# A change to a kernel

A Trainium2 kernel in raw Bass. Each change is traced through the code before it is run; then its result is given, and at the end why.

## The inputs

From the reference program:

~~~python
D_MODEL = 1024
BATCH = 1
SEQ = 512
DEPTH = 1
CHUNK = 64
Q_BLOCK = 128
EPS = 1e-6
NEG_INF = -1e30
MLA_HEADS = 8
MLA_Q_RANK = 384
MLA_KV_RANK = 256
MLA_NOPE_DIM = 64
MLA_ROPE_DIM = 32
MLA_V_DIM = 64
ROPE_BASE = 10000.0
SWA_Q_HEADS = 16
SWA_KV_HEADS = 2
SWA_GROUP = SWA_Q_HEADS // SWA_KV_HEADS
SWA_HEAD_DIM = 64
SWA_WINDOW = 128
SWA_WINDOW_CHUNKS = SWA_WINDOW // CHUNK
REL_BUCKETS = 32
REL_MAX_DIST = 128
D_FF = 2816
N_BRANCHES = 2
IN_SIZES = (MLA_Q_RANK, MLA_KV_RANK, MLA_ROPE_DIM,
            SWA_Q_HEADS * SWA_HEAD_DIM, SWA_KV_HEADS * SWA_HEAD_DIM, SWA_KV_HEADS * SWA_HEAD_DIM)
D_IN = sum(IN_SIZES)
IN_SPLIT_POINTS = tuple(int(s) for s in np.cumsum(IN_SIZES)[:-1])
MLA_OUT = MLA_HEADS * MLA_V_DIM
SWA_OUT = SWA_Q_HEADS * SWA_HEAD_DIM
kernel_name = "chunk_causal_hybrid_mla_swa_block"
_drawn_inputs = setup_inputs
def setup_inputs(seed: int = 0) -> dict:
    key = jax.random.key(seed)
    ks = jax.random.split(key, 24)
    def dense(k, fan_in, fan_out):
        return jax.random.normal(k, (DEPTH, fan_in, fan_out), jnp.float32) * fan_in ** -0.5
    def gain(k, dim):
        return 1.0 + 0.01 * jax.random.normal(k, (DEPTH, dim), jnp.float32)
    return {
        "x": jax.random.normal(ks[0], (BATCH, SEQ, D_MODEL), jnp.float32),
        "ffn1_norm": gain(ks[1], D_MODEL),
        "ffn1_w1": dense(ks[2], D_MODEL, D_FF),
        "ffn1_w3": dense(ks[3], D_MODEL, D_FF),
        "ffn1_w2": dense(ks[4], D_FF, D_MODEL),
        "mix_norm": gain(ks[5], D_MODEL),
        "w_in": dense(ks[6], D_MODEL, D_IN),
        "mla_q_norm": gain(ks[7], MLA_Q_RANK),
        "mla_w_uq": dense(ks[8], MLA_Q_RANK, MLA_HEADS * (MLA_NOPE_DIM + MLA_ROPE_DIM)),
        "mla_kv_norm": gain(ks[9], MLA_KV_RANK),
        "mla_w_ukv": dense(ks[10], MLA_KV_RANK, MLA_HEADS * (MLA_NOPE_DIM + MLA_V_DIM)),
        "rel_table": 0.5 * jax.random.normal(ks[11], (REL_BUCKETS, SWA_Q_HEADS), jnp.float32),
        "swa_sinks": 0.5 * jax.random.normal(ks[12], (DEPTH, SWA_Q_HEADS), jnp.float32),
        "w_gate": dense(ks[13], D_MODEL, N_BRANCHES * D_MODEL),
        "w_o_mla": dense(ks[14], MLA_OUT, D_MODEL),
        "w_o_swa": dense(ks[15], SWA_OUT, D_MODEL),
        "w_out": dense(ks[16], D_MODEL, D_MODEL),
        "ffn2_norm": gain(ks[17], D_MODEL),
        "ffn2_w1": dense(ks[18], D_MODEL, D_FF),
        "ffn2_w3": dense(ks[19], D_MODEL, D_FF),
        "ffn2_w2": dense(ks[20], D_FF, D_MODEL),
        "final_norm": 1.0 + 0.01 * jax.random.normal(ks[21], (D_MODEL,), jnp.float32),
    }
def setup_inputs(seed=0):
    import zlib
    import numpy as np
    out = dict(_drawn_inputs(seed))
    spreads = {}
    factors = {'ffn1_norm': 8.0,
     'mix_norm': 8.0,
     'mla_q_norm': 22.916,
     'mla_kv_norm': 25.453,
     'swa_sinks': 8.0,
     'ffn2_norm': 47.033,
     'final_norm': 30.078,
     'rel_table': 3.924}
    for name, (base, spread) in spreads.items():
        noise = np.random.default_rng([zlib.crc32(name.encode()), seed]).standard_normal(out[name].shape)
        drawn = base * np.exp(spread * noise) if base else spread * noise
        out[name] = __import__('jax').numpy.asarray(drawn.astype(out[name].dtype))
    for name, factor in factors.items():
        out[name] = (out[name] * factor).astype(out[name].dtype)
    return out
~~~

## The kernel

This version passes the check below. Parts that the changes do not touch are left out, as marked.

~~~python
import concourse.bass as bass
from concourse import mybir
from contextlib import ExitStack
import numpy as np
D, S, FF = 1024, 512, 2816
P = 128
KD = D // P
EPS = 1e-6
CHUNK = 64
NC = S // CHUNK
TT = S // P
NEG = -1e30
QR, KVR, ROPE, NOPE, VD = 384, 256, 32, 64, 64
# ... lines 14 to 17 left out
BAND = 2 * CHUNK
NDIST = BAND + CHUNK - 1
PARTS = (8, 8, 6)
UNIT = 8 * P
LINE = 4 * S
STAGED, SPLIT = 4, 2
U_KS, U_VS, U_QS, U_FILL, U_OA, U_OB, U_OUT, U_MIX = 0, 1, 2, 10, 36, 40, 48, 56
G_QS, G_FILL, G_OA, G_OB, G_OUT, G_MIX = 2, 10, 49, 57, 65, 73
FFN_UNITS = 2 * sum(PARTS) + KD * len(PARTS)
MIX_U = MIX_G = FFN_UNITS
FFN2_U, FFN2_G = MIX_U + U_MIX, MIX_G + G_MIX
UNITS = FFN2_U + FFN_UNITS
LAST_F = PARTS[-1]
LAST_U, LAST_G = UNITS - KD, FFN2_G + FFN_UNITS - KD
HALF = S // 2
ROW_TILES, ROW_COLS = HALF // P, D // 2
# ... lines 34 to 45 left out
def fillers():
    plan = [halves("latent", 0) + [("latent", 1, 0)],
# ... lines 48 to 52 left out
            [("newton", 0, "kv"), ("scale", 0, "kv"), ("gate", 0, 1), ("round", 0, "kv"), ("latent", 4, 0)],
# ... lines 54 to 69 left out
    total, spent, at = sum(cost[p[0]] for p in todo), 0, 0
    for n in range(steps):
        plan.append([])
        while at < len(todo) and (spent + cost[todo[at][0]] / 2) * steps < total * (n + 1):
# ... lines 74 to 82 left out
def group_of(kind, t, part):
    if kind in ("latent", "gate"):
        return (kind, t) if part == 1 else None
    return (kind, part) if kind in ("sum", "kpe") else (kind, t) if kind in ("uk", "uv", "uq") else None
def numbers():
    pieces = [p for slot in fillers() for p in slot] + halves("gate", 2 * KD - 1)
    units, groups, ends = {}, {}, {}
    for piece in pieces:
        group, unit = group_of(*piece), unit_of(*piece[:2])
        if group:
            groups[group] = G_FILL + len(groups)
        if unit:
            units.setdefault(unit, U_FILL + len(units))
            ends[units[unit]] = piece, (groups[group] + 1 if group else None)
# ... lines 97 to 112 left out
def used_up(kind, t, part):
    unit = UNIT_AT.get(unit_of(kind, t))
    return unit if unit is not None and LAST_PIECE[unit][0] == (kind, t, part) else None
# ... lines 116 to 118 left out
def trunk_layer(nc, x_t, gains, final_row, ffn1_w1, ffn1_w3, ffn1_w2, ffn2_w1, ffn2_w3, ffn2_w2, w_in, w_kpe, w_uk,
# ... lines 120 to 124 left out
    with ExitStack() as ctx:
        def sb(name, shape, dt=f32, scope=ctx, align=32):
            return scope.enter_context(nc.sbuf_tensor(name, shape, dt, align_bytes=align))
        def sem(name):
            return ctx.enter_context(nc.semaphore(name))
# ... lines 130 to 135 left out
        idn = sb("idn", [P, P])
# ... lines 137 to 152 left out
        sq = sb("sq", [P, 2, S])
# ... lines 154 to 157 left out
        with ExitStack() as ffn:
            h_hi = sb("h_hi", [P, max(PARTS), S], f32r, ffn, align=LINE)
            h_lo = sb("h_lo", [P, max(PARTS), S], f32r, ffn, align=LINE)
            a_rms = sb("a_rms", [P, 2, S], f32, ffn)
            silu = sb("silu", [P, 2, S], f32, ffn)
            hid = sb("hid", [P, 2, S], f32, ffn)
            hot = sb("hot", [BUCKETS, NDIST], f32, ffn)
            rel = sb("rel", [BUCKETS, SH], f32, ffn)
            rel_rows = sb("rel_rows", [SH, NDIST], f32, ffn)
            end_hi = sb("end_hi", [P, KD, LAST_F * P], f32r, ffn, align=LINE)
# ... lines 168 to 176 stand in the diff
            lat_half = sb("lat_half", [P, S], f32, r)
            lat_hi = sb("lat_hi", [P, 5, S], f32r, r, align=LINE)
            lat_lo = sb("lat_lo", [P, 5, S], f32r, r, align=LINE)
        with ExitStack() as r:
            summed = sb("summed", [P, 2 * KD + 1, S], f32r, r, align=LINE)
        gates = sb("gates", [P, 2 * KD + 1, S], f32, mix)
# ... lines 183 to 202 left out
        bank = [ctx.enter_context(nc.psum_tensor(f"bank{b}", [P, S], f32)) for b in range(8)]
        O_BANK, S_BANK, T_BANK, RMS_BANK = 2, 4, 6, 6
# ... lines 205 to 210 left out
        def group_bank(n):
            return bank[(n + (BANK_TURN if n >= MIX_G + G_OA else 0)) % 4]
# ... lines 213 to 243 left out
        om_hi_done, om_ready = sem("om_hi_done"), sem("om_ready")
        head_hi_done, head_ready = sem("head_hi_done"), sem("head_ready")
        gate_tanh = sem("gate_tanh")
        sum_made, sum_hi_done, sum_ready = sem("sum_made"), sem("sum_hi_done"), sem("sum_ready")
        end_hi_done, end_lo_done = sem("end_hi_done"), sem("end_lo_done")
        end_ready, end_read, end_sq, end_acc, end_clear = (
# ... lines 250 to 256 stand in the diff
        NORM_TILES = (KD, KD, KVR // P, QR // P, KD)
        NORM_X1, NORM_MIX, NORM_KV, NORM_Q, NORM_X2 = range(5)
        sq_base = [sum(NORM_TILES[:n]) for n in range(6)]
        norm_width = (D, D, KVR, QR, D)
        summed_at = {NORM_X1: (ss_ready, 1), NORM_MIX: (ss_ready, 2), NORM_KV: (grp_ready, MIX_G + GROUP_AT["sum", "kv"] + 1),
                     NORM_Q: (grp_ready, MIX_G + GROUP_AT["sum", "q"] + 1), NORM_X2: (ss_ready, 3)}
# ... lines 263 to 266 left out
        EPS_PART = EPS * D / P
# ... lines 268 to 275 left out
        def loop(eng, n, body, first=0, last=0):
            for i in range(first):
                body(i)
            if n - last - first == 1:
                body(first)
            elif n - last > first:
                with eng.Fori(first, n - last) as i:
                    body(i)
            for i in range(n - last, n):
# ... lines 285 to 303 left out
        out_cols = out[0].rearrange("(k p c) -> k p c", k=KD, p=P)
        out_rows = out[1].rearrange("(t p d) -> t p d", t=ROW_TILES, p=P)
        y_rows = [v[:, :, :].rearrange("p a b -> p (a b)") for v in (a_rms, silu)]
        gain_row = bias[:, :, :, :].rearrange("p a b c -> p (a b c)")
        PIECE = D // 4
        def piece_cols(piece):
# ... lines 310 to 315 stand in the diff
        first_sq = [v[:, n, :] for v in (sq, a_rms, silu, hid) for n in range(2)]
        def first_cols(n):
            return slice(FIRST[n][0] * P, FIRST[n][1] * P)
        def first_split(u, n):
            return slice(u * UNIT + FIRST[n][0] * P, u * UNIT + FIRST[n][1] * P)
        def first_load(eng, u, n):
# ... lines 322 to 327 left out
        def _(sp):
# ... lines 329 to 352 left out
            def first_loads():
# ... lines 354 to 366 left out
                for to, of in ((one, ones), (idn, ident)):
# ... lines 368 to 412 left out
            sp.dma_start(gain_row, final_row.to_broadcast([P, D])).then_inc(row_in, 16)
# ... lines 414 to 417 left out
            for first, end in SENT:
                sp.wait_ge(out_made, end)
                sp.dma_start(out_cols[first:end].rearrange("k p c -> p k c"), x[:, first:end, 0:HALF])\
                    .then_inc(out_sent, 16)
            for j in range(ROW_TILES):
                for piece in range(2):
                    sp.wait_ge(row_made, 2 * j + piece + 1)
                    sp.dma_start(out_rows[j, :, piece_cols(piece)], y_rows[j][:, piece_cols(piece)])\
                        .then_inc(out_sent, 16)
            sp.wait_ge(out_sent, 16 * (len(SENT) + 3 * ROW_TILES))
        @block.gpsimd
        def _(pool):
# ... lines 430 to 435 left out
            def add_square(n, t, i=0):
# ... lines 437 to 440 left out
                pool.tensor_tensor(acc[:, n % 2, :], acc[:, n % 2, :], sq[:, s % 2, :], ALU.add)\
# ... lines 442 to 446 left out
            def ffn_program(fb, n, bring=None):
                if n is None:
                    pool.memset(acc_end[:, :], EPS_PART).then_inc(end_clear, 1)
                for p, nf in enumerate(PARTS):
# ... lines 451 to 484 left out
            def filler(kind, t, part):
                rope_rows = slice(NOPE, P)
                if kind == "latent" and part == 1:
                    n, first = (NORM_KV, 0) if t < 2 else (NORM_Q, 2)
# ... lines 489 to 517 left out
            for k in range(KD):
# ... lines 519 to 521 left out
                pool.tensor_tensor(acc_end[:, :], acc_end[:, :], sq_end[:, k % 2, :], ALU.add).then_inc(end_acc, 1)
        @block.scalar
        def _(act):
# ... lines 525 to 535 left out
            def square(n, src, t, i=0):
                s = sq_base[n] + t
                nc.scalar.activation(sq[:, s % 2, :], src, ACT.Square).then_inc(sq_done, 1)
            def square_free(n, t, i=0):
                wait_past(act, acc_done, sq_base[n] + t - 1 + 4 * i)
            def scale_hi(layer, t, i=0):
                k = 4 * i + t
                nc.scalar.activation(xg_hi[:, k, :], x[:, k, :], ACT.Copy,
                                     scale=gain[:, layer * KD + k, :]).then_inc(xg_hi_done, 1)
            def up_tile(u, g, f, j, i):
                split_hi(u + SPLIT, i)
                act.wait_ge(grp_read, g + 1 + 4 * i)
                nc.scalar.activation(silu[:, j, :], a_rms[:, j, :], ACT.Tanh, scale=0.5).then_inc(tanh_done, 1)
                split_hi(u + 1 + SPLIT, i)
                act.wait_ge(grp_read, g + 2 + 4 * i)
                nc.scalar.activation(h_hi[:, 2 * i + j, :], hid[:, j, :], ACT.Copy).then_inc(h_hi_done, 1)
# ... lines 552 to 569 left out
            def x_norm_root(n, ahead=()):
# ... lines 571 to 574 left out
                nc.scalar.activation(rms[:, :], bank[RMS_BANK][:, :], ACT.Ln, scale=1.0 / D).then_inc(x_log, 1)
                act.wait_ge(x_log, X_NORMS.index(n) + 1)
                nc.scalar.activation(rms[:, :], rms[:, :], ACT.Exp, scale=-0.5).then_inc(x_root, 1)
            def ffn_program(u, g, fb, of, n, layer):
                for p, nf in enumerate(PARTS):
# ... lines 580 to 582 left out
                    if p == 0:
# ... lines 584 to 589 left out
                        for j in range(2):
# ... lines 591 to 596 left out
                            nc.scalar.activation(h_hi[:, j, :], hid[:, j, :], ACT.Copy).then_inc(h_hi_done, 1)
# ... lines 598 to 625 left out
            for k in range(KD):
                if k == 1:
                    split_hi(2)
                nc.scalar.activation(first_sq[k], x[:, k, :], ACT.Square).then_inc(sq_done, 1)
# ... lines 630 to 632 left out
            def exponentials(n):
# ... lines 634 to 643 left out
                else:
                    i = m_step(n)[1]
                    keys = query_keys(i)
                    nc.scalar.activation(probs[:, n % 2, 0:keys], b[:, 0:keys], ACT.Exp, bias=nmax[:, n % 2, 0:1],
                                         scale=q_scale[:, i:i + 1], accum_out=den[:, n % 2, 0:1]).then_inc(exp_done, 1)
# ... lines 649 to 675 left out
            def filler(kind, t, part):
                if kind == "latent" and part == 1:
                    n, first = (NORM_KV, 0) if t < 2 else (NORM_Q, 2)
                    act.wait_ge(grp_read, g + GROUP_AT["latent", t] + 1)
                    square_free(n, t - first)
                    square(n, lat[:, t, :], t - first)
                    if t >= 2:
                        nc.scalar.activation(lat_hi[:, t, :], lat[:, t, :], ACT.Copy, scale=gain[:, 4 * KD + t, :])\
                            .then_inc(q_hi_done, 1)
                elif kind == "root" and part == "kv":
                    act.wait_ge(grp_read, g + GROUP_AT["sum", "kv"] + 1)
                    nc.scalar.activation(lat_root, lat_half[:, :], ACT.Ln, scale=-2.0).then_inc(lat_log, 1)
                    act.wait_ge(lat_log, 1)
                    nc.scalar.activation(lat_root, lat_root, ACT.Exp, scale=-0.5).then_inc(lat_rooted, 1)
                elif kind == "split":
                    split_hi(u + UNIT_AT[part, t])
# ... lines 692 to 699 left out
                elif kind == "round":
                    act.wait_ge(lat_scaled, 1)
                    for k in LATENT[part][1]:
# ... lines 703 to 725 left out
                elif kind == "tanh" or kind == "gate" and part == 1 and t >= EARLY_GATES:
                    act.wait_ge(grp_read, g + GROUP_AT["gate", t] + 1)
                    nc.scalar.activation(gate_at(t), gate_at(t), ACT.Tanh, scale=0.5).then_inc(gate_tanh, 1)
            def split_next(pieces):
                for piece in pieces:
                    if used_up(*piece) is not None and used_up(*piece) + SPLIT not in SPLIT_IN_SLOT:
                        split_hi(u + used_up(*piece) + SPLIT)
# ... lines 733 to 746 left out
            for n in range(STEPS):
# ... lines 748 to 754 left out
                for piece in PLAN[n + 1]:
                    if piece in AHEAD_OF_EXP:
                        filler(*piece)
# ... lines 758 to 766 left out
                for piece in PLAN[n]:
                    if piece[0] == "latent":
                        filler(*piece)
                for piece in PLAN[n + 1]:
                    if piece[0] != "latent" and piece not in AHEAD_OF_EXP:
                        filler(*piece)
# ... lines 773 to 791 left out
            loop(act, 2, ob_tiles, first=1)
# ... lines 793 to 796 left out
            nc.scalar.preload_act_table_set(LOG_EXP)
            for k in range(KD):
                if k + AHEAD < KD:
                    end_split(k + AHEAD)
                act.wait_ge(end_read, k + 1)
                if k >= 2:
                    act.wait_ge(end_acc, k - 1)
                nc.scalar.activation(sq_end[:, k % 2, :], x[:, k, 0:HALF], ACT.Square).then_inc(end_sq, 1)
                nc.scalar.activation(x[:, k, 0:HALF], x[:, k, 0:HALF], ACT.Copy, scale=gain[:, 3 * KD + k, :])\
                    .then_inc(out_scaled, 1)
            def root_end():
                act.wait_ge(end_summed, 1)
                nc.scalar.activation(rms[:, 0:HALF], bank[END_SUM][:, 0:HALF], ACT.Ln, scale=1.0 / D).then_inc(x_log, 1)
                act.wait_ge(x_log, len(X_NORMS) + 1)
                nc.scalar.activation(rms[:, 0:HALF], rms[:, 0:HALF], ACT.Exp, scale=-0.5).then_inc(end_root, 1)
            for j in range(ROW_TILES):
                for d in range(2):
# ... lines 814 to 829 stand in the diff
                act.wait_ge(row_scaled, j + 1)
                act.dma_start(out_rows[j, :, row_cols(0)], y_rows[j][:, row_cols(0)]).then_inc(out_sent, 16)
        @block.vector
        def _(dve):
            def end_split(k):
                dve.wait_ge(end_hi_done, k + 1)
                nc.vector.scalar_tensor_tensor(out=end_lo[:, k, :], in0=staged[:, (LAST_U + k) % STAGED, 0:LAST_F * P],
                                               scalar=0.25, in1=end_hi[:, k, :].bitcast(f32),
# ... lines 838 to 852 left out
            def variance(n, b, signal):
                dve.wait_ge(*summed_at[n])
                nc.vector.tensor_scalar(var[:, :], b[:, 0:TT], 1.0 / norm_width[n], EPS, ALU.mult, ALU.add)\
                    .then_inc(signal, 1)
            def query_scales():
# ... lines 858 to 868 left out
                done(nc.vector.scalar_tensor_tensor(out=rstd[:, :], in0=corr[:, :], scalar=1.5, in1=rstd[:, :],
                                                    op0=ALU.add, op1=ALU.mult))
# ... lines 871 to 873 left out
            def newton(r, sums, half_squared, step, done, signal):
                nc.vector.tensor_tensor(half_squared, r, r, ALU.mult).then_inc(step, 1)
                dve.wait_ge(step, 2 * done + 1)
                nc.vector.scalar_tensor_tensor(out=half_squared, in0=sums, scalar=-0.5 / D, in1=half_squared,
                                               op0=ALU.mult, op1=ALU.mult).then_inc(step, 1)
                dve.wait_ge(step, 2 * done + 2)
                nc.vector.scalar_tensor_tensor(out=r, in0=half_squared, scalar=1.5, in1=r, op0=ALU.add, op1=ALU.mult)\
# ... lines 881 to 890 left out
            def read_a(g, j, i):
                dve.wait_ge(grp_ready, g + 1 + 4 * i)
                nc.vector.tensor_tensor(a_rms[:, j, :], group_bank(g)[:, :], rms[:, :], ALU.mult).then_inc(grp_read, 1)
            def finish_silu(f, j, i):
                dve.wait_ge(tanh_done, f + 1 + 2 * i)
                nc.vector.scalar_tensor_tensor(out=silu[:, j, :], in0=silu[:, j, :], scalar=1.0, in1=a_rms[:, j, :],
                                               op0=ALU.add, op1=ALU.mult).then_inc(silu_step, 1)
                dve.wait_ge(silu_step, 2 * f + 1 + 4 * i)
                nc.vector.tensor_tensor(silu[:, j, :], silu[:, j, :], rms[:, :], ALU.mult).then_inc(silu_step, 1)
            def read_b(g, f, j, i):
# ... lines 901 to 903 left out
                nc.vector.tensor_tensor(hid[:, j, :], group_bank(g)[:, :], silu[:, j, :], ALU.mult).then_inc(grp_read, 1)
# ... lines 905 to 910 left out
            def down_tiles(u, g, factor, layer, i):
                for j in range(4):
                    k = 4 * i + j
                    dve.wait_ge(grp_ready, g + j + 1 + 4 * i)
                    nc.vector.scalar_tensor_tensor(out=x[:, k, :], in0=group_bank(g + j)[:, :], scalar=factor,
                                                   in1=x[:, k, :], op0=ALU.mult, op1=ALU.add).then_inc(grp_read, 1)
# ... lines 917 to 919 left out
            def ffn_program(u, g, fb, layer, n, bring=None):
                for p, nf in enumerate(PARTS):
# ... lines 922 to 946 left out
                    else:
                        loop(dve, nf // 2, up, last=1 if u + 2 * nf == LAST_U else 0)
# ... lines 949 to 1002 left out
            def scores(n):
# ... lines 1004 to 1011 left out
                if n < W_STEPS:
                    c, kv = n // 2, n % 2
                    tiles = b[:, :].rearrange("p (t k) -> p t k", t=4)
                    first = CHUNK if c == 0 else 0
# ... lines 1016 to 1060 left out
            def filler(kind, t, part):
# ... lines 1062 to 1068 left out
                elif kind == "sum" and part == "kv":
                    dve.wait_ge(grp_ready, g + gg + 1)
                    nc.vector.tensor_scalar(lat_half[:, :], filler_bank(gg)[:, :], -0.5 / KVR, -0.5 * EPS,
                                            ALU.mult, ALU.add).then_inc(grp_read, 1)
# ... lines 1073 to 1086 left out
                elif kind == "newton":
# ... lines 1088 to 1092 left out
                    nc.vector.scalar_tensor_tensor(out=lat_root, in0=root_sq[:, :], scalar=1.5, in1=lat_root,
                                                   op0=ALU.add, op1=ALU.mult).then_inc(lat_step, 1)
# ... lines 1095 to 1107 left out
                elif kind == "rest":
                    for k in LATENT[part][1]:
# ... lines 1110 to 1112 left out
                elif kind == "kpe" and part == 0:
# ... lines 1114 to 1135 left out
                elif kind == "gate" and part == 1:
# ... lines 1137 to 1142 left out
            def split_next(pieces):
                for piece in pieces:
                    if used_up(*piece) is not None and used_up(*piece) + SPLIT not in SPLIT_IN_SLOT:
                        split_lo(u + used_up(*piece) + SPLIT)
# ... lines 1147 to 1171 left out
            for piece in PLAN[0]:
                filler(*piece)
            for n in range(STEPS):
# ... lines 1175 to 1191 left out
                for piece in PLAN[n + 1]:
                    filler(*piece)
# ... lines 1194 to 1198 left out
            for d in range(KD):
# ... lines 1200 to 1205 left out
                nc.vector.scalar_tensor_tensor(out=gate_at(2 * d), in0=gate_at(2 * d), scalar=1.0,
                                               in1=group_bank(g + G_OA + d)[:, :], op0=ALU.add, op1=ALU.mult)\
# ... lines 1208 to 1210 left out
            def ob_tiles(i):
                for j in range(4):
# ... lines 1213 to 1216 left out
                    nc.vector.scalar_tensor_tensor(out=gate_at(2 * k + 1), in0=gate_at(2 * k + 1), scalar=1.0,
                                                   in1=group_bank(g + G_OB + j)[:, :], op0=ALU.add, op1=ALU.mult)\
# ... lines 1219 to 1221 left out
                    nc.vector.tensor_tensor(gsum[:, j % 2, :], gate_at(2 * k), gate_at(2 * k + 1), ALU.add)\
                        .then_inc(sum_made, 1)
            loop(dve, 2, ob_tiles, first=1)
# ... lines 1225 to 1228 left out
            for k in range(KD):
# ... lines 1230 to 1232 left out
                nc.vector.tensor_tensor(x[:, k, 0:HALF], group_bank(LAST_G + k)[:, 0:HALF], x[:, k, 0:HALF], ALU.add)\
                    .then_inc(end_read, 1)
            def finish_columns():
                dve.wait_ge(end_root, 1)
                newton(rms[:, 0:HALF], bank[END_SUM][:, 0:HALF], root_sq[:, 0:HALF], end_step, 0, end_rms)
                dve.wait_ge(out_scaled, KD)
                for k in range(KD):
                    nc.vector.tensor_tensor(x[:, k, 0:HALF], x[:, k, 0:HALF], rms[:, 0:HALF], ALU.mult)\
# ... lines 1241 to 1251 stand in the diff
                dve.wait_ge(row_root, j + 1)
                dve.wait_ge(row_step, 2 * j + 1)
                nc.vector.scalar_tensor_tensor(out=tok_half[:, one_col], in0=tok_root[:, one_col],
                                               scalar=tok_part[:, one_col], in1=tok_root[:, one_col],
                                               op0=ALU.mult, op1=ALU.mult).then_inc(row_step, 1)
                dve.wait_ge(row_step, 2 * j + 2)
                nc.vector.scalar_tensor_tensor(out=tok_rstd[:, one_col], in0=tok_half[:, one_col], scalar=1.5,
                                               in1=tok_root[:, one_col], op0=ALU.add, op1=ALU.mult)\
                    .then_inc(row_rstd, 1)
# ... lines 1261 to 1267 stand in the diff
                if j == 0:
                    finish_columns()
                dve.wait_ge(row_sq, 2 * j + 1)
                nc.vector.tensor_scalar(tok_part[:, j:j + 1], tok_sq[:, 2 * j:2 * j + 1], 1.0 / D, EPS,
# ... lines 1272 to 1277 stand in the diff
                                                   op0=ALU.mult, op1=ALU.mult).then_inc(row_made, 1)
        @block.tensor
        def _(pe):
            def three(o, w_cols, u, hi, lo, start, stop):
                wh, wl = w_hi[:, u % SPLIT, w_cols], w_lo[:, u % SPLIT, w_cols]
                nc.tensor.matmul(o, wh, hi, start=start, stop=False)
                nc.tensor.matmul(o, wh, lo, start=False, stop=False)
                return nc.tensor.matmul(o, wl, hi, start=False, stop=stop)
            def unit_ready(u, i=0):
                pe.wait_ge(lo_done, u + 1 + 4 * i)
            def bank_free(g, i=0):
                wait_past(pe, grp_read, g - 3 + 4 * i)
                return group_bank(g)
            def product(u, g, src, nk, i=0, arrive=None):
                unit_ready(u, i)
                o = bank_free(g, i)[:, :]
                for k in range(nk):
                    if arrive:
                        pe.wait_ge(arrive[0], arrive[1] + k + 1)
                    last = three(o, slice(k * P, (k + 1) * P), u, *src(k), k == 0, k == nk - 1)
                last.then_inc(grp_ready, 1)
            def pair_product(u, g, src, nk, i=0, arrive=None):
                for half in range(2):
                    for j in range(2):
# ... lines 1302 to 1304 left out
                        for k in range(half * nk // 2, (half + 1) * nk // 2):
                            if arrive and j == 0:
                                pe.wait_ge(arrive[0], arrive[1] + k + 1)
                            last = three(group_bank(g + j)[:, :], slice(k * P, (k + 1) * P), u + j, *src(k),
                                         k == 0, k == nk - 1)
                        if half == 1:
                            last.then_inc(grp_ready, 1)
            def from_x(k):
                return xg_hi[:, k, :], xg_lo[:, k, :]
            def from_hidden(k):
                return h_hi[:, k, :], h_lo[:, k, :]
# ... lines 1316 to 1329 left out
            def sum_squares(n, b, signal):
                pe.wait_ge(acc_done, sq_base[n + 1])
                for t in range(TT):
                    last = nc.tensor.matmul(b[:, t:t + 1], acc[:, n % 2, norm_rows(t)], ones_32[:, 0:1],
                                            start=True, stop=True)
                last.then_inc(signal, 1)
            def ffn_program(u, g, fb, layer, n, bring=None):
                for p, nf in enumerate(PARTS):
# ... lines 1338 to 1368 left out
            def first_pair():
                for pair in range(KD // 2):
                    for j in range(2):
# ... lines 1372 to 1380 left out
                        for k in (2 * pair, 2 * pair + 1):
# ... lines 1382 to 1389 left out
                            last = nc.tensor.matmul(bank[j][:, :], first_wlo[:, cols], xg_hi[:, k, :],
                                                    start=False, stop=k == KD - 1)
                        if pair == KD // 2 - 1:
                            last.then_inc(grp_ready, 1)
# ... lines 1394 to 1398 left out
            def band_scores(c):
# ... lines 1400 to 1405 left out
                for pair in range(SG // 2):
                    for kv in range(SKV):
                        rows = slice(kv * SD, (kv + 1) * SD)
                        last = nc.tensor.matmul(bank[S_BANK + kv][:, pair * BAND:(pair + 1) * BAND],
                                                qs[rows, pair, c, :, :].rearrange("p a b -> p (a b)"),
                                                ks[rows, c * CHUNK:c * CHUNK + BAND], start=True, stop=True)
                        if pair == SG // 2 - 1:
                            last.then_inc(s_ready, 1)
# ... lines 1414 to 1435 left out
            for w in range(U_QS, U_FILL):
                product(u + w, g + w, from_x, KD)
                if w == 3:
                    pe.wait_ge(grp_read, g + U_VS + 1)
                    pe.wait_ge(rel_copied, 1)
                    for c in range(NC):
                        last = nc.tensor.transpose(bank[S_BANK + c // 4][:, (c % 4) * P:(c % 4 + 1) * P],
                                                   vs_t[:, c * CHUNK:c * CHUNK + BAND], idn[:, :])
                    last.then_inc(vband_banked, 1)
            def transposes(n):
# ... lines 1446 to 1452 left out
                for t in range(4 if n < W_STEPS else m_step(n)[1] + 1):
                    last = nc.tensor.transpose(b[:, t * P:(t + 1) * P], probs[:, n % 2, t * P:(t + 1) * P], idn[:, :])
                last.then_inc(t_ready, 1)
# ... lines 1456 to 1483 left out
            def half_product(uu, r, half):
# ... lines 1485 to 1487 left out
                for k in range(4 * half, 4 * half + 4):
                    last = three(filler_bank(r)[:, :], slice(k * P, (k + 1) * P), uu, *from_x(k), k == 0, k == KD - 1)
                if half == 1:
                    last.then_inc(grp_ready, 1)
            def filler(kind, t, part):
                gg = GROUP_AT.get((kind, t) if kind in ("latent", "gate") else group_of(kind, t, part))
                if kind == "latent":
                    half_product(u + UNIT_AT[kind, t], gg, part)
                elif kind == "kpe" and part == 0:
                    o = next_bank(gg)
                    pe.wait_ge(kpe_weights, 1)
                    for turn in range(2):
                        for c in range(P // ROPE):
                            k = 2 * c + turn
                            last = nc.tensor.matmul(o[c * ROPE:(c + 1) * ROPE, :], rot[:, k * ROPE:(k + 1) * ROPE],
                                                    x[:, k, :], start=turn == 0, stop=turn == 1)
                    last.then_inc(grp_ready, 1)
                elif kind == "kpe":
                    o = next_bank(gg)
                    pe.wait_ge(rot_lo_done, 1)
                    for of in range(2):
                        last = nc.tensor.matmul(o[:, :], query_lo[:, 4, 0:P], query_lo[:, 2 + of, :], start=of == 0,
                                                stop=of == 1)
                    last.then_inc(grp_ready, 1)
                elif kind == "gate":
                    half_product(u + UNIT_AT[kind, t], gg, part)
                elif kind == "sum" and part == "kv":
# ... lines 1515 to 1519 left out
                elif kind == "sum":
                    sum_squares(LATENT[part][0], next_bank(gg), grp_ready)
                elif kind == "uk":
# ... lines 1523 to 1526 left out
                    for k in range(2):
                        last = three(o, slice((2 * t + k) * P, (2 * t + k + 1) * P), uu, *latent(k),
                                     k == 0, k == 1)
                    last.then_inc(grp_ready, 1)
                elif kind == "uv":
# ... lines 1532 to 1534 left out
                    for k in range(2):
# ... lines 1536 to 1539 left out
                        last = nc.tensor.matmul(o, cl, vh, start=False, stop=k == 1)
                    last.then_inc(grp_ready, 1)
                elif kind == "uq":
# ... lines 1543 to 1546 left out
                    for k in range(3):
                        tile = t % 2 * 3 + k
                        last = three(o, slice(tile * P, (tile + 1) * P), uu, *latent(2 + k),
                                     k == 0, k == 2)
                    last.then_inc(grp_ready, 1)
            filler(*PLAN[0][0])
            band_scores(0)
            for piece in PLAN[0][1:]:
                filler(*piece)
            for n in range(STEPS):
# ... lines 1557 to 1569 left out
                for piece in PLAN[n + 1]:
                    filler(*piece)
# ... lines 1572 to 1575 left out
            for d in range(KD):
# ... lines 1577 to 1581 left out
                for k in range(4):
                    tile = d % 2 * 4 + k
                    last = three(o, slice(tile * P, (tile + 1) * P), uu, om[:, 0, k, :], om[:, 1, k, :], k == 0, k == 3)
                last.then_inc(grp_ready, 1)
# ... lines 1586 to 1598 left out
            def end_product(k, tiles=range(LAST_F)):
                o = group_bank(LAST_G + k)[:, 0:HALF]
                if tiles[0] == 0:
                    pe.wait_ge(lo_done, LAST_U + k + 1)
                    if k < 4:
                        pe.wait_ge(grp_read, LAST_G - 3 + k)
                    else:
                        pe.wait_ge(end_read, k - 3)
                for f in tiles:
                    if k == 0:
                        pe.wait_ge(h_ready, 2 * sum(PARTS) - LAST_F + f + 1)
                    w_cols = slice(f * P, (f + 1) * P)
                    hi, lo = h_hi[:, f, 0:HALF], h_lo[:, f, 0:HALF]
                    nc.tensor.matmul(o, end_hi[:, k, w_cols], hi, start=f == 0, stop=False)
                    nc.tensor.matmul(o, end_hi[:, k, w_cols], lo, start=False, stop=False)
                    last = nc.tensor.matmul(o, end_lo[:, k, w_cols], hi, start=False, stop=f == LAST_F - 1)
                if tiles[-1] == LAST_F - 1:
# ... lines 1616 to 1634 stand in the diff
                end_product(k, range(LAST_F - 1, LAST_F))
            for k in range(2, KD):
                end_product(k)
            pe.wait_ge(grp_read, LAST_G - 2 * LAST_F)
            row_product(0, 0)
            pe.wait_ge(end_acc, KD)
# ... lines 1641 to 1667 left out
def lay_out(a):
# ... lines 1669 to 1678 left out
    q_cols = w_in[:, q0:k0].reshape(D, SH, SD)[:, heads].reshape(D, SH * SD)
# ... lines 1680 to 1684 left out
    for at, v in ((Q_ROPE, uq_rope), (Q_NOPE, uq_nope)):
        for n, t in enumerate(at):
# ... lines 1687 to 1691 left out
    gate = tiles(a["w_gate"][0]).reshape(2, KD, P, D).transpose(1, 0, 2, 3)
    oa = tiles(a["w_o_mla"][0]).reshape(4, 2, P, 4 * P).transpose(0, 2, 1, 3)
    ob = a["w_o_swa"][0].reshape(SH, SD, D)[heads].reshape(SH * SD, D)
# ... lines 1695 to 1698 left out
    out = dict(x_t=a["x"][0].T.reshape(KD, P, S), gains=gains, final_row=a["final_norm"].reshape(1, D))
    for n in (1, 2):
        for w in ("w1", "w3", "w2"):
            out[f"ffn{n}_{w}"] = tiles(a[f"ffn{n}_{w}"][0])
    for w in ("w1", "w3"):
        first = out[f"ffn1_{w}"].copy()
        first[0] = first[0].reshape(P, 2, UNIT // 2).transpose(1, 0, 2).reshape(P, UNIT)
        out[f"ffn1_{w}"] = first
    out.update(w_in=tiles(big), w_kpe=kpe.reshape(KD, P, ROPE).transpose(1, 0, 2).reshape(P, -1),
               w_uk=uk.transpose(1, 0, 2).reshape(P, -1), w_uv=uv.reshape(P, -1), w_uq=uq.reshape(3, P, 6 * P),
               w_gate=gate.reshape(16, P, D), w_oa=oa.reshape(4, P, UNIT), w_ob=tiles(ob), w_out=tiles(a["w_out"][0]),
# ... lines 1710 to 1712 left out
def kernel(**inputs):
# ... lines 1714 to 1721 left out
    args["out"] = nc.dram_tensor("out", (2, S * D // 2), mybir.dt.float32, kind="ExternalOutput").ap()
# ... lines 1723 to 1725 left out
    return np.concatenate([y[0].reshape(D, S // 2).T, y[1].reshape(S // 2, D)])[None]
~~~

## The check

Each version is built for the chip and then run in the instruction-level simulator with its race detector on. The run must end, and the outputs must be finite and agree with the reference within bounds. A version can fail by a data race, a semaphore race, a deadlock, NaN or inf, wrong values, a read of memory that it has not written, or a refusal by the build. The simulator fills memory that was never written with NaN and refuses most reads of bytes that still belong to an earlier tile.

## Change 1, to the kernel above

~~~diff
--- before.py
+++ after.py
@@ -168,9 +168,9 @@
             end_lo = sb("end_lo", [P, KD, LAST_F * P], f32r, ffn, align=LINE)
             sq_end = sb("sq_end", [P, 2, HALF], f32, ffn)
             acc_end = sb("acc_end", [P, HALF], f32, ffn)
-            tok_sq, tok_part, tok_var, tok_log, tok_root, tok_half, tok_rstd = (
-                sb(n, [P, 2 * ROW_TILES], f32, ffn) for n in
-                ("tok_sq", "tok_part", "tok_var", "tok_log", "tok_root", "tok_half", "tok_rstd"))
+            tok_sq, tok_part, tok_var, tok_root, tok_half, tok_rstd = (
+                sb(n, [P, 2 * ROW_TILES + 1], f32, ffn) for n in
+                ("tok_sq", "tok_part", "tok_var", "tok_root", "tok_half", "tok_rstd"))
         mix = ctx
         with ExitStack() as r:
             lat = sb("lat", [P, 5, S], f32, r)
@@ -250,7 +250,7 @@
             sem("end_ready"), sem("end_read"), sem("end_sq"), sem("end_acc"), sem("end_clear"))
         end_summed, end_root, end_step, end_rms = sem("end_summed"), sem("end_root"), sem("end_step"), sem("end_rms")
         row_in, row_ready, row_sq, row_gained = sem("row_in"), sem("row_ready"), sem("row_sq"), sem("row_gained")
-        row_part, row_var, row_log, row_root = sem("row_part"), sem("row_var"), sem("row_log"), sem("row_root")
+        row_part, row_var, row_root = sem("row_part"), sem("row_var"), sem("row_root")
         row_step, row_rstd = sem("row_step"), sem("row_rstd")
         row_made, row_scaled = sem("row_made"), sem("row_scaled")
         out_scaled, out_made, out_sent = sem("out_scaled"), sem("out_made"), sem("out_sent")
@@ -310,6 +310,8 @@
             return slice(D // 2 + piece * PIECE, D // 2 + (piece + 1) * PIECE)
         def row_cols(d):
             return slice(d * ROW_COLS, (d + 1) * ROW_COLS)
+        def row_pieces(q):
+            return ((0, 2), (2, 4)) if q == 2 * ROW_TILES - 1 else ((0, 4),)
         def row_tokens(j):
             return slice(HALF + j * P, HALF + (j + 1) * P)
         first_whi, first_wlo = (v[:, :, :].rearrange("p a b -> p (a b)") for v in (end_hi, end_lo))
@@ -814,16 +816,17 @@
                     q = 2 * j + d
                     if d == 0:
                         act.wait_ge(row_gained, j + 1)
-                    else:
-                        act.wait_ge(row_ready, q + 1)
-                    nc.scalar.activation(sq[:, d, :], group_bank(LAST_G + KD + q)[:, :], ACT.Square,
-                                         accum_out=tok_sq[:, q:q + 1]).then_inc(row_sq, 1)
+                    for n, (a, b) in enumerate(row_pieces(q)):
+                        if d == 1:
+                            act.wait_ge(row_ready, q + n + 1)
+                        nc.scalar.activation(sq[:, d, a * P:b * P], group_bank(LAST_G + KD + q + n)[:, a * P:b * P],
+                                             ACT.Square, accum_out=tok_sq[:, q + n:q + n + 1]).then_inc(row_sq, 1)
                     if q == 0:
                         root_end()
+                        nc.scalar.preload_act_table_set("abs_reciprocal_sqrt_and_small")
                 act.wait_ge(row_var, j + 1)
-                nc.scalar.activation(tok_log[:, j:j + 1], tok_var[:, j:j + 1], ACT.Ln).then_inc(row_log, 1)
-                act.wait_ge(row_log, j + 1)
-                nc.scalar.activation(tok_root[:, j:j + 1], tok_log[:, j:j + 1], ACT.Exp, scale=-0.5).then_inc(row_root, 1)
+                nc.scalar.activation(tok_root[:, j:j + 1], tok_var[:, j:j + 1], ACT.Abs_reciprocal_sqrt)\
+                    .then_inc(row_root, 1)
                 act.wait_ge(row_rstd, j + 1)
                 nc.scalar.activation(y_rows[j][:, row_cols(0)], y_rows[j][:, row_cols(0)], ACT.Copy,
                                      scale=tok_rstd[:, j:j + 1]).then_inc(row_scaled, 1)
@@ -1241,11 +1244,16 @@
                         .then_inc(out_made, 1)
             def token_root(j):
                 one_col = slice(j, j + 1)
-                dve.wait_ge(row_sq, 2 * j + 2)
-                dve.wait_ge(row_part, j + 1)
-                nc.vector.scalar_tensor_tensor(out=tok_var[:, one_col], in0=tok_sq[:, 2 * j + 1:2 * j + 2],
-                                               scalar=1.0 / D, in1=tok_part[:, one_col], op0=ALU.mult, op1=ALU.add)\
-                    .then_inc(row_var, 1)
+                pieces = len(row_pieces(2 * j + 1))
+                part = tok_part[:, one_col]
+                for n in range(pieces):
+                    total = tok_var[:, one_col] if n == pieces - 1 else tok_half[:, one_col]
+                    dve.wait_ge(row_sq, 2 * j + 2 + n)
+                    dve.wait_ge(row_part, j + 1 + n)
+                    nc.vector.scalar_tensor_tensor(out=total, in0=tok_sq[:, 2 * j + 1 + n:2 * j + 2 + n],
+                                                   scalar=1.0 / D, in1=part, op0=ALU.mult, op1=ALU.add)\
+                        .then_inc(row_var if n == pieces - 1 else row_part, 1)
+                    part = total
                 dve.wait_ge(row_var, j + 1)
                 nc.vector.tensor_scalar(tok_part[:, one_col], tok_var[:, one_col], -0.5, None, ALU.mult)\
                     .then_inc(row_step, 1)
@@ -1261,7 +1269,7 @@
                 dve.wait_ge(row_rstd, j + 1)
             dve.wait_ge(row_in, 16)
             for j in range(ROW_TILES):
-                first, second = (group_bank(LAST_G + KD + 2 * j + d) for d in range(2))
+                first = group_bank(LAST_G + KD + 2 * j)
                 dve.wait_ge(row_ready, 2 * j + 1)
                 nc.vector.tensor_tensor(y_rows[j][:, row_cols(0)], first[:, :], gain_row[:, row_cols(0)], ALU.mult)\
                     .then_inc(row_gained, 1)
@@ -1272,6 +1280,7 @@
                                         ALU.mult, ALU.add).then_inc(row_part, 1)
                 token_root(j)
                 for piece in range(2):
+                    second = group_bank(LAST_G + KD + 2 * j + 1 + (piece if len(row_pieces(2 * j + 1)) == 2 else 0))
                     nc.vector.scalar_tensor_tensor(out=y_rows[j][:, piece_cols(piece)],
                                                    in0=second[:, piece * PIECE:(piece + 1) * PIECE],
                                                    scalar=tok_rstd[:, j:j + 1], in1=gain_row[:, piece_cols(piece)],
@@ -1616,19 +1625,23 @@
                     last.then_inc(end_ready, 1)
             def row_product(j, d):
                 q = 2 * j + d
-                o = group_bank(LAST_G + KD + q)
-                pe.wait_ge(end_read, KD + q - 3)
-                for c in range(4):
-                    nc.tensor.matmul(o[:, c * P:(c + 1) * P], x[:, 4 * d + c, row_tokens(j)], idn[:, :],
-                                     start=c == 0, stop=False, is_transpose=True)
-                y = o[:, :].rearrange("p (k c) -> p k c", k=4)
-                for f in range(LAST_F):
-                    hi, lo = h_hi[:, f, row_tokens(j)], h_lo[:, f, row_tokens(j)]
-                    wh, wl = (w[:, 4 * d:4 * d + 4, f * P:(f + 1) * P] for w in (end_hi, end_lo))
-                    nc.tensor.matmul(y, hi, wh, start=False, stop=False)
-                    nc.tensor.matmul(y, hi, wl, start=False, stop=False)
-                    last = nc.tensor.matmul(y, lo, wh, start=False, stop=f == LAST_F - 1)
-                last.then_inc(row_ready, 1)
+                for n, (a, b) in enumerate(row_pieces(q)):
+                    o = group_bank(LAST_G + KD + q + n)
+                    pe.wait_ge(end_read, KD + min(q + n - 3, 0))
+                    if n == 1:
+                        pe.wait_ge(row_gained, 1)
+                        pe.wait_ge(row_sq, 1)
+                    y = o[:, :].rearrange("p (k c) -> p k c", k=4)
+                    for c in range(a, b):
+                        nc.tensor.matmul(o[:, c * P:(c + 1) * P], x[:, 4 * d + c, row_tokens(j)], idn[:, :],
+                                         start=c == a, stop=False, is_transpose=True)
+                    for f in range(LAST_F):
+                        hi, lo = h_hi[:, f, row_tokens(j)], h_lo[:, f, row_tokens(j)]
+                        wh, wl = (w[:, 4 * d + a:4 * d + b, f * P:(f + 1) * P] for w in (end_hi, end_lo))
+                        nc.tensor.matmul(y[:, a:b, :], hi, wh, start=False, stop=False)
+                        nc.tensor.matmul(y[:, a:b, :], hi, wl, start=False, stop=False)
+                        last = nc.tensor.matmul(y[:, a:b, :], lo, wh, start=False, stop=f == LAST_F - 1)
+                    last.then_inc(row_ready, 1)
             for k in range(2):
                 end_product(k, range(LAST_F - 1))
             for k in range(2):
~~~

### Trace

1. The hunks in order.
- Buffers: `tok_log` goes. The other `tok_*` buffers become `[P, 2 * ROW_TILES + 1]` = [128, 5] fp32.
- Semaphores: `row_log` goes.
- Helper: `row_pieces(q)` is added, giving ((0,2),(2,4)) for q = 3 and ((0,4),) otherwise.
- ScalarE: Square runs per piece into `sq[:, d, a*P:b*P]` and `tok_sq[:, q+n]`. A table preload follows `root_end()`. Ln then Exp becomes one `Abs_reciprocal_sqrt`.
- VectorE `token_root`: adds one or two partial sums, with `tok_half` as the intermediate and an extra `row_part` increment.
- VectorE row loop: `second` is chosen per piece.
- TensorE `row_product`: loops over pieces, writes group `LAST_G + KD + q + n`, and has new waits on `row_gained` and `row_sq`.

2. Sizes. HALF = 256, so `ROW_TILES` = 2 and q is 0..3. `tok_sq` columns q+n are 0, 1, 2, 3, 4, and width 5 holds them. Each buffer grows from 16 to 20 bytes per partition, and one buffer is removed, so space closes. No printed line still names `tok_log` or `row_log`.

3. Banks. `group_bank(n)` is modulo 4 with a constant turn at this range. Groups `LAST_G+KD+0..3` take four distinct banks, and the new group +4 returns to the bank of q = 0. Can that bank still be in use when TensorE overwrites it? Its readers are VectorE's `tensor_tensor(y_rows[0]..., first[:, :], ...)`, which raises `row_gained` to 1, and ScalarE's Square at q = 0, which raises `row_sq` to 1. TensorE runs `pe.wait_ge(row_gained, 1)` and `pe.wait_ge(row_sq, 1)` at n = 1 before the first transpose. Both increments sit on the reading instructions themselves, so the reads are complete. The PSUM page's collision rule is met.

4. The `end_read` wait. The old values were KD+q-3 = 5, 6, 7, 8. The new `KD + min(q + n - 3, 0)` gives 5, 6, 7, 8 and, for q = 3, n = 1, again 8. `end_read` ends at 8 because the loop runs KD times, so a wait of 9 would have hung, and `min` avoids that. The last earlier tenant of the bank that `end_read` counts, k = 4, was read at `end_read` 5.

5. Could `END_SUM` be the reused bank? Its definition is left out. The printed order has `row_product(0, 0)` and then `pe.wait_ge(end_acc, KD)`. The sum is consumed by `finish_columns()`, which the VectorE stream reaches after reading `first`. Bank q = 0 holds row 0 during that time, and ScalarE's `root_end()` reads `bank[END_SUM]` after its Square. If `END_SUM` were this bank, could the reuse hurt? `newton` reads the sums in `finish_columns()`, which is not covered by `row_gained` 1. The base, however, would have needed to put the sum over row 0's unread data, and no wait for that is printed between them. The sum's issue lines are left out, so this is taken as a separate bank.

6. Accumulation bits, q = 3. At n = 0, c = 0 has start=True and c = 1 start=False, then matmuls without start add on `y[:, 0:2, :]`. At n = 1, c = 2 has start=True in the other bank and clears its whole 2 KiB. Transpose c = 3 finds clear bits and overwrites. The matmuls on `y[:, 2:4, :]`, columns 256..511, find bits set by the fp32 transposes and add. The PSUM page says an fp32 transpose does set the bits. Columns 0..255 of that bank keep old row-0 data that nobody reads afterwards.

7. Shapes. `wh` for n = 1 is `end_hi[:, 6:8, f*P:(f+1)*P]`, [128, 2, 128]. The target is [128, 2, 128] and the stationary `hi` is [128, 128]. Transposes read `x[:, 6]` and `x[:, 7]`, the same features. These agree.

8. `row_ready` counts are q0 → 1, q1 → 2, q2 → 3, q3n0 → 4, q3n1 → 5. ScalarE waits q+n+1 when d = 1, giving 2, 4, 5. VectorE waits 1 and 3. For d = 0 the ScalarE wait is `row_gained` 1 and 2. All match, with one producer engine in order.

9. `row_sq` counts are 1, 2, 3, then 4 and 5. VectorE waits 1 and 2 for j = 0, then 3, 4 and 5 for j = 1. Each matches the column it then reads: 0, 1, 2, 3, 4. Only ScalarE increments it, so TensorE's wait of 1 has one meaning.

10. `row_part` in `token_root`.
- j = 0: the `tensor_scalar` makes 1. The single trip waits 1 and writes `tok_var[:, 0]`, making `row_var` 1.
- j = 1: the `tensor_scalar` makes 2. Trip n = 0 waits 2, writes `tok_half[:, 1]` and makes 3. Trip n = 1 waits `j + 1 + n` = 3, reads `tok_half[:, 1]`, writes `tok_var[:, 1]` and makes `row_var` 2.

The VectorE page says that the DRAIN does not make a same-engine read-after-write safe, and the wait of 3 orders this one.

11. Is `tok_half[:, 1]` or `tok_part[:, 1]` overwritten too early? The Newton step rewrites `tok_part` after `dve.wait_ge(row_var, j + 1)` and `tok_half` after `row_step` 3. Trip n = 1 is complete at `row_var` 2, and trip n = 0 at `row_part` 3. Column 1 has no earlier user. Both hazards close.

12. ScalarE writes of `sq[:, 1, ...]`. The q = 3 halves are disjoint. The q = 1 write is complete before, because `act.wait_ge(row_var, 1)` stands between and VectorE reached that only past `row_sq` 2. The two Squares use separate accumulator columns, and the two partial sums plus `tok_part` cover all 1024 features.

13. ScalarE tables. `root_end()` issues the last Ln and Exp, and then the set is changed. Afterwards only Square, `Abs_reciprocal_sqrt` and Copy are issued. The Trainium skill's ScalarE page says cheap functions appear in every set and that a compiler pass puts a load before an activation that needs one. Whether the builder takes the name `abs_reciprocal_sqrt_and_small` is not stated there. The accuracy warning names Rsqrt and Reciprocal, and does not cover this function. Numerically, `tok_root` ≈ var^-0.5 is refined by (1.5 - 0.5·var·r²)·r, which squares a small relative error. The input is a positive mean square plus EPS.

14. The removed `row_log` wait ordered Ln before Exp through `tok_log`. The single instruction reads `tok_var` after `row_var`, and `row_root` still counts one per j.

15. VectorE final reads. For j = 0 both pieces use group +1. For j = 1, piece 0 reads group +3 columns 0..255 and piece 1 reads group +4 columns 256..511, exactly where TensorE wrote. They follow `row_rstd` 2, which lies behind `row_sq` 5 and `row_ready` 5. ScalarE's reads of both banks are over by then, so no two readers meet in a bank. `row_made` counts are unchanged.

16. Does the new TensorE wait close a cycle? `row_gained` 1 needs only `row_ready` 1, and `row_sq` 1 needs only `row_gained` 1. Neither depends on q = 3, so there is none.

17. Weighing. No fault was met. The riskiest access is the second half of q = 3 written into row 0's bank, closed by `pe.wait_ge(row_gained, 1)` and `pe.wait_ge(row_sq, 1)`. What remains uncertain is the activation function and set name as the builder takes them, and the unseen `END_SUM`. The forecast is a pass.

Verdict before the run: it passes the check (chance of passing: 87 in 100).

### Result

The version passed the check. It also gave the right result on a Trainium2 chip.

## Why change 1 passed

A near version failed with a data race:

~~~text
PsumBankConflict: PSUM bank conflict (core 0): Activation READ(bank1) and the earlier PE WRITE(bank1) both use PSUM bank 1, partitions 0-31, and nothing orders them: the earlier instruction is PE instruction #5019 and engine Activation is only synchronized with PE instructions through #5000.
Prior Instruction I-8895 :  PE Matmult out=[dt.float32@bank1_set+256:[[512, 128], [1, 256]]] in=[dt.float32r@end_lo_set+5248:[[6144, 128], [768, 2], [1, 128]], dt.float32r@h_hi_set+2944:[[4096, 128], [1, 128]]] start_tensor_calc=False stop_tensor_calc=False tile_size=(128, 128) tile_position=(0, 0) 
[cut]
~~~

From that version to this one:

~~~diff
--- before.py
+++ after.py
@@ -820,5 +820,5 @@
                         if d == 1:
                             act.wait_ge(row_ready, q + n + 1)
-                        nc.scalar.activation(sq[:, d, a * P:b * P], group_bank(LAST_G + KD + q)[:, a * P:b * P],
+                        nc.scalar.activation(sq[:, d, a * P:b * P], group_bank(LAST_G + KD + q + n)[:, a * P:b * P],
                                              ACT.Square, accum_out=tok_sq[:, q + n:q + n + 1]).then_inc(row_sq, 1)
                     if q == 0:
@@ -1270,5 +1270,5 @@
             dve.wait_ge(row_in, 16)
             for j in range(ROW_TILES):
-                first, second = (group_bank(LAST_G + KD + 2 * j + d) for d in range(2))
+                first = group_bank(LAST_G + KD + 2 * j)
                 dve.wait_ge(row_ready, 2 * j + 1)
                 nc.vector.tensor_tensor(y_rows[j][:, row_cols(0)], first[:, :], gain_row[:, row_cols(0)], ALU.mult)\
@@ -1281,4 +1281,5 @@
                 token_root(j)
                 for piece in range(2):
+                    second = group_bank(LAST_G + KD + 2 * j + 1 + (piece if len(row_pieces(2 * j + 1)) == 2 else 0))
                     nc.vector.scalar_tensor_tensor(out=y_rows[j][:, piece_cols(piece)],
                                                    in0=second[:, piece * PIECE:(piece + 1) * PIECE],
@@ -1625,8 +1626,11 @@
             def row_product(j, d):
                 q = 2 * j + d
-                o = group_bank(LAST_G + KD + q)
-                pe.wait_ge(end_read, KD + q - 3)
-                y = o[:, :].rearrange("p (k c) -> p k c", k=4)
-                for a, b in row_pieces(q):
+                for n, (a, b) in enumerate(row_pieces(q)):
+                    o = group_bank(LAST_G + KD + q + n)
+                    pe.wait_ge(end_read, KD + min(q + n - 3, 0))
+                    if n == 1:
+                        pe.wait_ge(row_gained, 1)
+                        pe.wait_ge(row_sq, 1)
+                    y = o[:, :].rearrange("p (k c) -> p k c", k=4)
                     for c in range(a, b):
                         nc.tensor.matmul(o[:, c * P:(c + 1) * P], x[:, 4 * d + c, row_tokens(j)], idn[:, :],
~~~

The place that could most easily have broken is q = 3, whose product is now split so that ScalarE squares the first half while TensorE makes the second.

In the near version `o = group_bank(LAST_G + KD + q)` served both pieces. After `row_ready` 4, ScalarE read columns 0 to 255 of the bank that TensorE was still writing from column 256. The message fits exactly. `end_lo_set+5248` is 6·768 + 5·128, so k = 6 and f = 5. `h_hi_set+2944` is 5·512 + 384, so j = 1. The output starts at +256. The second half has 2 transposes and 18 matmuls. If #5000 carries the increment to 4, #5019 is its `hi`, `wl` matmul at f = 5.

The deciding rule is the PSUM page's: two engines must not use one bank × quadrant at once, disjoint columns included. The message applies it too.

Here `group_bank(LAST_G + KD + q + n)` moves the second half to another bank, and ScalarE and VectorE follow it there. Group +4 is row 0's bank again. `pe.wait_ge(row_gained, 1)` and `pe.wait_ge(row_sq, 1)` hold the write until both readers are complete. Dropping those two waits was not run.

`end_read` stays capped at 8 by `min`, and `row_part` 3 orders the intermediate sum.

The trace in hindsight. The forecast was right. Step 3 decided it, with steps 8 and 15 on the split's counts and readers.

Step 16 is false: "`row_gained` 1 needs only `row_ready` 1" and "`row_sq` 1 needs only `row_gained` 1". VectorE also passes `dve.wait_ge(row_in, 16)` first, and ScalarE's earlier stream waits on `end_read` and `end_acc`. None of these printed waits needs q = 3, so the conclusion stands.

Step 2's reason for the space does not hold: seven buffers of 16 bytes are 112 bytes per partition and six of 20 are 120, so the sum grows. With the default `align=32` each buffer fits one 32-byte step either way, and the build accepted the layout.

Step 5 rested on the left-out definition of `END_SUM`, and step 13 partly on an unstated set name and function. The simulator pass settles that the build accepts that name. The pass on the chip settles that the function and table work there, and that `END_SUM` caused no visible harm.

To carry over. When a PSUM result is split so that one engine reads the first part while TensorE still writes the next, check that the parts lie in different banks or different 32-partition quadrants, and that a reused bank × quadrant waits for every earlier reader.
